# A change to a kernel

A Trainium2 kernel in raw Bass. Each change is traced through the code before it is run; then its result is given, and at the end why.

## The inputs

From the reference program:

~~~python
D_MODEL = 1024
BATCH = 1
SEQ = 512
DEPTH = 1
DEC_BATCH = 8
DEC_SEQ = 1
PAST_LEN = 4096
PAGE_SIZE = 128
N_META = 16
RET_HEADS = 4
RET_DK = 128
RET_DV = 256
RET_CHUNK = 128
MLA_HEADS = 8
Q_LORA = 384
KV_LORA = 256
NOPE_DIM = 64
ROPE_DIM = 32
QK_DIM = NOPE_DIM + ROPE_DIM
V_DIM = 64
ATTN_BLOCK = 128
D_FF = 4 * D_MODEL
ROPE_BASE = 10000.0
EPS = 1e-6
RET_QK_W = RET_HEADS * RET_DK
RET_V_W = RET_HEADS * RET_DV
MLA_V_W = MLA_HEADS * V_DIM
SPLITS = (RET_QK_W, RET_QK_W, RET_V_W, RET_V_W, Q_LORA, KV_LORA, ROPE_DIM, D_MODEL, D_MODEL)
IN_W = sum(SPLITS)
kernel_name = "retnet_mla_gated_hybrid_step"
_drawn_inputs = setup_inputs
def setup_inputs(seed: int = 0) -> dict:
    key = jax.random.key(seed)
    ks = jax.random.split(key, 22)
    n_pages = PAST_LEN // PAGE_SIZE
    used = DEC_BATCH * n_pages
    n_pool = used + max(1, used // 4)
    f32 = jnp.float32
    nrm = lambda k, shape, s: jax.random.normal(k, shape, f32) * s
    gain = lambda k, shape: 1.0 + 0.02 * jax.random.normal(k, shape, f32)
    page_table = jax.random.permutation(ks[5], n_pool)[:used].reshape(DEC_BATCH, n_pages).astype(jnp.int32)
    return {
        'x_prompt': nrm(ks[0], (BATCH, SEQ, D_MODEL), 1.0),
        'x_sample': nrm(ks[1], (DEC_BATCH, DEC_SEQ, D_MODEL), 1.0),
        'cache_ckv': nrm(ks[2], (DEPTH, n_pool, PAGE_SIZE, KV_LORA), 1.0),
        'cache_krope': nrm(ks[3], (DEPTH, n_pool, PAGE_SIZE, ROPE_DIM), 1.0),
        'state_ret': nrm(ks[4], (DEPTH, DEC_BATCH, RET_HEADS, RET_DK, RET_DV), 0.3),
        'page_table': page_table,
        'meta_tokens': nrm(ks[6], (N_META, D_MODEL), 1.0),
        'norm_mix': gain(ks[7], (DEPTH, D_MODEL)),
        'w_in': nrm(ks[8], (DEPTH, D_MODEL, IN_W), D_MODEL ** -0.5),
        'g_qa': gain(ks[9], (DEPTH, Q_LORA)),
        'w_qb': nrm(ks[10], (DEPTH, Q_LORA, MLA_HEADS * QK_DIM), Q_LORA ** -0.5),
        'g_kva': gain(ks[11], (DEPTH, KV_LORA)),
        'w_uk': nrm(ks[12], (DEPTH, KV_LORA, MLA_HEADS, NOPE_DIM), KV_LORA ** -0.5),
        'w_uv': nrm(ks[13], (DEPTH, KV_LORA, MLA_HEADS, V_DIM), KV_LORA ** -0.5),
        'g_qn': gain(ks[14], (DEPTH, QK_DIM)),
        'g_kn': gain(ks[15], (DEPTH, QK_DIM)),
        'w_ret_o': nrm(ks[16], (DEPTH, RET_V_W, D_MODEL), RET_V_W ** -0.5),
        'w_mla_o': nrm(ks[17], (DEPTH, MLA_V_W, D_MODEL), MLA_V_W ** -0.5),
        'w_out': nrm(ks[18], (DEPTH, D_MODEL, D_MODEL), D_MODEL ** -0.5),
        'norm_ffn': gain(ks[19], (DEPTH, D_MODEL)),
        'w_up': nrm(ks[20], (DEPTH, D_MODEL, D_FF), D_MODEL ** -0.5),
        'w_down': nrm(ks[21], (DEPTH, D_FF, D_MODEL), D_FF ** -0.5),
    }
def setup_inputs(seed=0):
    import zlib
    import numpy as np
    out = dict(_drawn_inputs(seed))
    spreads = {}
    factors = {'cache_ckv': 3.962,
     'cache_krope': 7.271,
     'g_qa': 8.0,
     'g_kva': 2.81,
     'g_qn': 8.0,
     'g_kn': 8.0,
     'norm_ffn': 3.236}
    for name, (base, spread) in spreads.items():
        noise = np.random.default_rng([zlib.crc32(name.encode()), seed]).standard_normal(out[name].shape)
        drawn = base * np.exp(spread * noise) if base else spread * noise
        out[name] = __import__('jax').numpy.asarray(drawn.astype(out[name].dtype))
    for name, factor in factors.items():
        out[name] = (out[name] * factor).astype(out[name].dtype)
    return out
~~~

## The kernel

This version passes the check below. Parts that the changes do not touch are left out, as marked.

~~~python
import numpy as np
import concourse.bass as bass
from concourse import mybir
F32 = mybir.dt.float32
F32R = mybir.dt.float32r
I32 = mybir.dt.int32
BF16 = mybir.dt.bfloat16
ALU = mybir.AluOpType
ACT = mybir.ActivationFunctionType
AX = mybir.AxisListType
P = 128
D = 1024
KD = D // P
N_META, SEQ = 16, 512
NPROMPT = N_META + SEQ
# ... lines 16 to 24 left out
MH, QL, KVL, ND, RD, VD = 8, 384, 256, 64, 32, 64
QK = ND + RD
# ... lines 27 to 34 left out
    at, out = 0, {}
# ... lines 36 to 48 left out
        self.nc, self.at = nc, at
# ... lines 50 to 59 left out
def rsqrt(dve, y, t, tmp, chain, at, done):
    dve.tensor_scalar(y.bitcast(I32), t.bitcast(I32), -0.5, float(0x5F3759DF), ALU.mult, ALU.add).then_inc(chain, 1)
    for n in range(3):
# ... lines 63 to 67 left out
        dve.scalar_tensor_tensor(y, tmp, 1.5, y, ALU.add, ALU.mult).then_inc(chain if n < 2 else done, 1)
def rsqrt_step(dve, i, y, t, tmp, chain, at, done):
    if i == 0:
        dve.tensor_scalar(y.bitcast(I32), t.bitcast(I32), -0.5, float(0x5F3759DF), ALU.mult, ALU.add).then_inc(chain, 1)
# ... lines 72 to 77 left out
    else:
        dve.scalar_tensor_tensor(y, tmp, 1.5, y, ALU.add, ALU.mult).then_inc(done if i == 9 else chain, 1)
def project_tokens(nc, m, ps, ring, att):
# ... lines 81 to 110 left out
    sums, means, inv = ([p(f"{x}{n}", [P, NT, MH]) for n in range(2)] for x in ("qk_sums", "qk_means", "qk_inv"))
# ... lines 112 to 125 left out
    refq, warm, inv_done, rope_step, rope_done, k_roped, stored = (
        sem("p1_" + s) for s in ("rsqrtq", "warm", "inv_done", "rope_step", "rope_done", "k_roped", "stored"))
# ... lines 128 to 131 left out
    turned = ps[1][:].rearrange("p b n -> p (b n)")[:, 0:5 * P].rearrange("p (k n) -> p k n", k=5)
    rx_ps = ps[2][:].rearrange("p b n -> p (b n)")
    def sync(sp):
# ... lines 135 to 150 left out
        for src, dp, ds in ((m.ctok, m.o_ckv_p, m.o_ckv_s), (m.krtok, m.o_kr_p, m.o_kr_s)):
            sp.dma_start(dp[0:4 * P, :].rearrange("(t p) r -> p t r", p=P), src[:, 0:4, :]).then_inc(stored, 16)
            sp.dma_start(dp[4 * P:NPROMPT, :], src[0:TAIL, 4, :]).then_inc(stored, 16)
# ... lines 154 to 160 left out
    def scalar(act):
        def z_evac(t):
            n, d = TILES[t][1], z_ps[t]
            act.wait_ge(z_done, t + 1)
            nc.scalar.activation(z1[0:n, t, 0:QL], d[0:n, 0, 0:QL], ACT.Copy, scale=rtok[0:n, t:t + 1]).then_inc(z_out, 1)
            nc.scalar.activation(z1[0:n, t, QL:W1N], d[0:n, 1, 0:W1N - QL], ACT.Copy, scale=rtok[0:n, t:t + 1]).then_inc(z_out, 1)
# ... lines 167 to 171 left out
        def turned_hi(t):
            t0, n = TILES[t]
            act.wait_ge(tr_done, t + 1)
            nc.scalar.activation(qch[:, :, t0:t0 + n], turned[:, :, 0:n], ACT.Copy).then_inc(qc_hi, 1)
        def small_hi(j):
            dst, src = ((wqh, wqr), (ukh, ukr), (uvh, uvr))[j]
            act.wait_ge(small_in[j], 16)
            nc.scalar.activation(dst[:], src[:], ACT.Copy).then_inc(sm_hi, 1)
        def q_evac(t):
            n, d = TILES[t][1], ps[3 - t % 2]
            act.wait_ge(q_done, t + 1)
            nc.scalar.activation(m.q[0:n, t, :].rearrange("p (b n) -> p b n", b=2), d[0:n, :, 0:MH * QK // 2], ACT.Copy).then_inc(q_out, 1)
# ... lines 184 to 186 left out
        def kv_evac(t):
# ... lines 188 to 190 left out
            nc.scalar.activation(m.k[0:n, t, :, 0:ND], heads, ACT.Copy).then_inc(kv_out, 1)
            nc.scalar.activation(m.v[0:n, t, :], d[0:n, 1, :], ACT.Copy).then_inc(kv_out, 1)
# ... lines 193 to 195 left out
        nc.scalar.activation(krm[:], krs[:], ACT.Copy).then_inc(warm, 1)
        act.wait_ge(gmix_in, 16)
        for k in range(KD):
            act.wait_ge(x_in[k], 16)
            nc.scalar.activation(m.xh[:, k, :], xr[:, k, :], ACT.Copy, scale=c("gmix")[:, k:k + 1]).then_inc(x_hi, 1)
            act.wait_ge(w1_in[k], 16)
            nc.scalar.activation(w1h[:, k, :], w1r[:, k, :], ACT.Copy).then_inc(w1_hi, 1)
# ... lines 203 to 215 left out
        for t in range(NT):
            n = TILES[t][1]
            nc.scalar.activation(diag[0:n, t, 0:n], c("ident")[0:n, 0:n], ACT.Copy, scale=rtok[0:n, t:t + 1]).then_inc(diag_set, 1)
# ... lines 219 to 221 left out
        nc.scalar.activation(m.rx[:], rx_ps[:, 0:T], ACT.Copy).then_inc(rx_set, 1)
# ... lines 223 to 240 left out
    def gpsimd(pool):
        pool.wait_ge(consts_in, 32)
        cs, sn = c("cos"), c("sin")
        for t, (t0, n) in enumerate(TILES):
# ... lines 245 to 252 left out
            nc.gpsimd.tensor_tensor(m.krtok[0:n, t, 16:32], rt[0:n, 2, 0, :], rt[0:n, 3, 0, :], ALU.add).then_inc(kr_done, 1)
# ... lines 254 to 258 left out
        for t, (t0, n) in enumerate(TILES):
# ... lines 260 to 270 left out
            nc.gpsimd.tensor_tensor(b, rt[0:n, 2], rt[0:n, 3], ALU.add).then_inc(rope_done, 1)
    def vector(dve):
# ... lines 273 to 276 left out
        for k in range(KD):
# ... lines 278 to 282 left out
            if k:
                dve.wait_ge(x_sq, k + 1)
                wait(dve, x_sum, k - 1)
                dve.tensor_tensor(xsum[:], xsum[:], xsq[:, k % 2, :], ALU.add).then_inc(x_sum, 1)
# ... lines 287 to 289 left out
        dve.tensor_scalar(t_tok[:, 0:4], ps[3][:, 0, 0:4], 1.0 / D, EPS, ALU.mult, ALU.add).then_inc(rms_in, 1)
        dve.tensor_scalar(t_tok[0:n4, 4:5], ps[3][0:n4, 0, 4:5], 1.0 / D, EPS, ALU.mult, ALU.add).then_inc(rms_in, 1)
# ... lines 292 to 298 left out
        def inverse_rms(i):
            a, b = GROUPS[i]
            for t in range(a, b):
                n = TILES[t][1]
                dve.wait_ge(ss_done, 2 * t + 2)
                dve.tensor_scalar(uu[0:n, t, 0:1], ss[0:n, t, 0:1], 1.0 / QL, EPS, ALU.mult, ALU.add).then_inc(t1_ready, 1)
                dve.tensor_scalar(uu[0:n, t, 1:2], ss[0:n, t, 1:2], 1.0 / KVL, EPS, ALU.mult, ALU.add).then_inc(t1_ready, 1)
# ... lines 306 to 317 left out
        def turned_lo(t):
            t0, n = TILES[t]
            dve.wait_ge(qc_hi, t + 1)
            dve.tensor_tensor(qcl[:, :, t0:t0 + n], turned[:, :, 0:n], qch[:, :, t0:t0 + n].bitcast(F32), ALU.subtract).then_inc(qc_lo, 1)
        def reduce(x, t):
            n, u = TILES[t][1], NT * x + t
            dve.wait_ge(sq_done, u + 1)
            dve.tensor_reduce(sums[x][0:n, t], sq[0:n, u % 2, :, 0:ND] if x else sq[0:n, u % 2], AX.X, ALU.add).then_inc(red_done, 1)
        def inverse(x, part):
# ... lines 327 to 329 left out
            if x:
                dve.wait_ge(krm_done, 1)
                dve.scalar_tensor_tensor(means[x][:, a:b], sums[x][:, a:b], 1.0 / QK, krm[:, a:b].unsqueeze(2).to_broadcast([P, b - a, MH]),
                                         ALU.mult, ALU.add).then_inc(mean_done, 1)
            else:
                dve.tensor_scalar(means[x][:, a:b], sums[x][:, a:b], 1.0 / QK, EPS, ALU.mult, ALU.add).then_inc(mean_done, 1)
            dve.wait_ge(mean_done, i + 1)
            rsqrt(dve, inv[x][:, a:b], means[x][:, a:b], sums[x][:, a:b], refq, RSQRT_STEPS * i, inv_done)
            dve.wait_ge(inv_done, i + 1)
# ... lines 339 to 362 left out
        dve.tensor_scalar(krm[:], krs[:], 1.0 / QK, EPS, ALU.mult, ALU.add).then_inc(krm_done, 1)
# ... lines 364 to 376 left out
    def tensor(pe):
# ... lines 378 to 385 left out
        def turn(t):
# ... lines 387 to 390 left out
            for j in range(5):
                src = qan[t % 2][0:n, j * P:(j + 1) * P] if j < 3 else m.ctok[0:n, t, (j - 3) * P:(j - 2) * P]
                mm = nc.tensor.transpose(turned[:, j, 0:n], src, c("ident")[0:n, 0:n])
# ... lines 394 to 421 left out
        for t, (t0, n) in enumerate(TILES):
            mm = nc.tensor.matmul(ps[3][0:n, 0, t:t + 1], xsum[:, t0:t0 + n], c("ones")[:, 0:1], start=True, stop=True, skip_group_check=True)
# ... lines 424 to 435 left out
        for t, (t0, n) in enumerate(TILES):
            mm = nc.tensor.matmul(rx_ps[:, t0:t0 + n], c("ones")[0:n, :], diag[0:n, t, 0:n], start=True, stop=True, skip_group_check=True)
# ... lines 438 to 464 left out
NQ = SEQ // P
STEPS = MH * (NQ + 2)
# ... lines 467 to 472 left out
class PromptAttention:
    def __init__(self, nc, m, ps, ring, z_out):
        self.nc, self.m, self.ps, self.ring, self.d_z = nc, m, ps, ring, z_out
        sem = nc.alloc_semaphore
        p = Plan(nc, m.b0)
        self.probs, self.probs_t = ([p(f"{x}{n}", shape) for n in range(2)] for x, shape in (("probs", [P, NPROMPT]), ("probs_t", [P, NQ, P])))
        self.identb, self.maskb = p("ident_b", [P, P], BF16), p("mask_b", [P, P], BF16)
        self.short, self.short_t, self.short_v = p("short_probs", [P, NQ, MH, N_META]), p("short_probs_t", [P, NQ, P]), p("short_values", [P, NQ, MH * VD])
        self.gq = p("gq", [P, 1])
        self.neg, self.total, self.inv = (p(x, [P, 4]) for x in ("neg_max", "total", "inv_total"))
# ... lines 483 to 497 stand in the diff
    def step(self, i):
        if not 0 <= i < STEPS:
            return None, None
        h, x = divmod(i, NQ + 2)
        return h, x - 2
    def normalize(self, dve, h):
        n, m = TILES[4][1], self.m
        for of, inv in zip((m.q[:].rearrange("p t (h d) -> p t h d", h=MH), m.k[:]), m.qk_inv):
# ... lines 506 to 511 stand in the diff
        ring = self.ring
        wait(sp, ring.lo_done, g - 1)
        sp.dma_start(ring.raw[g % 2][:], self.m.d_wmain[retention_tile(g)]).then_inc(ring.loaded[g % 2], 16)
    def store(self, sp, g):
        sp.wait_ge(self.half_out, 2 * g + 2)
        sp.dma_start(self.d_z[:, g, :], self.staged[:, g % 4, :]).then_inc(self.stored[g % 4], 16)
    def split_hi(self, act, g):
# ... lines 519 to 521 left out
        self.nc.scalar.activation(ring.hi[s][:], ring.raw[s][:], ACT.Copy).then_inc(ring.hi_done, 1)
# ... lines 523 to 526 left out
    def evacuate(self, dve, half):
# ... lines 528 to 531 left out
        else:
            dve.wait_ge(self.half_done, g + 1)
            if g >= 4:
                dve.wait_ge(self.stored[g % 4], 16 * (g // 4))
        at = slice(b * HT, (b + 1) * HT)
        self.nc.vector.tensor_tensor(self.staged[:, g % 4, at], self.ps[3][:, b, 0:HT], m.rx[:, at], ALU.mult).then_inc(self.half_out, 1)
    def eighth(self, pe, n):
# ... lines 539 to 542 left out
        if quarter == 0:
            pe.wait_ge(ring.lo_done, g + 1)
            wait(pe, self.half_out, half - 1)
# ... lines 546 to 549 left out
        if quarter == 3:
            mm.then_inc(ring.product if b else self.half_done, 1)
# ... lines 552 to 568 left out
    def tensor(self, pe):
        nc, m, ps, flat = self.nc, self.m, self.ps, self.flat
        ident = m.const("ident")
        def buffer_free(i):
            h, t = self.step(i - 2)
            if h is None:
# ... lines 575 to 579 left out
            else:
                pe.wait_ge(self.exp_done, NQ * h + t + 1)
        def queries(i, h):
            pe.wait_ge(self.normed, 4 * h + 2)
            for t, (t0, n) in enumerate(TILES):
                mm = nc.tensor.transpose(flat[i % 2][0:QK, t0:t0 + n], m.q[0:n, t, QK * h:QK * (h + 1)], ident[0:n, 0:n])
            mm.then_inc(self.tq, 1)
        def keys(i, h):
            pe.wait_ge(self.normed, 4 * h + 4)
            for t, (t0, n) in enumerate(TILES):
                mm = nc.tensor.transpose(flat[i % 2][0:QK, t0:t0 + n], m.k[0:n, t, h, :], ident[0:n, 0:n])
            mm.then_inc(self.tk, 1)
        def scores(i, h, t):
            to, q, k = flat[i % 2], self.qts[h % 2][0:QK, N_META + t * P:N_META + (t + 1) * P], self.kts[h % 2]
            own, end = N_META + t * P, N_META + (t + 1) * P
# ... lines 595 to 597 left out
            pe.wait_ge(self.mask_set, 2)
            for a, e in ((0, min(end, BANK)), (BANK, end)):
                if a < e:
                    nc.tensor.matmul(to[:, a:e], q, k[0:QK, a:e], start=True, stop=False)
                    a = max(a, own)
                    mm = nc.tensor.matmul(to[:, a:e], self.identb[:], self.maskb[:, a - own:e - own], start=False, stop=True)
# ... lines 604 to 620 stand in the diff
            h, t = self.step(i)
            if h is not None:
                buffer_free(i)
                if t == -2:
                    queries(i, h)
                elif t == -1:
                    keys(i, h)
                else:
                    scores(i, h, t)
# ... lines 630 to 636 stand in the diff
            h, t = self.step(i - LAG_TURN)
            if h is not None and t >= 0:
                turn(h, t)
        pe.wait_ge(self.exp_done, NQ * MH)
        pe.wait_ge(self.short_done, NQ * MH)
        for t in range(NQ):
            mm = nc.tensor.transpose(ps[0][:, 0, t * P:(t + 1) * P], self.short[:, t].rearrange("p h n -> p (h n)"), ident)
        mm.then_inc(self.short_turned, 1)
    def short_place(self, t):
        return (self.ps[0][:, 1, :], self.ps[1][:, 0, :], self.ps[1][:, 1, :], self.ps[2][:, 0, :])[t]
    def short_values(self, pe):
# ... lines 648 to 679 stand in the diff
            act.wait_ge(self.tq, h + 1)
            act.wait_ge(self.gq_done, 1)
            nc.scalar.activation(self.qts[h % 2][0:QK, :], flat[i % 2][0:QK, 0:T], ACT.Copy, scale=self.gq[0:QK, :]).then_inc(self.q_ready, 1)
            act.wait_ge(self.q_ready, h + 1)
            nc.scalar.activation(m.q_new[0:QK, h, :], self.qts[h % 2][0:QK, NPROMPT:T], ACT.Copy).then_inc(self.q_new, 1)
        def exp(i, h, t):
            u, end = NQ * h + t, N_META + (t + 1) * P
            act.wait_ge(self.max_done, u + 1)
            wait(act, self.pt_done, u - 1)
            wait(act, self.short_done, u - 1)
            wait(act, self.inv_done, u - 3)
            nc.scalar.activation(self.probs[u % 2][:, 0:end], flat[i % 2][:, 0:end], ACT.Exp, bias=self.neg[:, u % 4:u % 4 + 1],
                                 accum_out=self.total[:, u % 4:u % 4 + 1]).then_inc(self.exp_done, 1)
# ... lines 693 to 700 stand in the diff
                queries(i, h)
            if i == 0:
                nc.scalar.activation(self.identb[:], m.const("ident"), ACT.Copy).then_inc(self.mask_set, 1)
                nc.scalar.activation(self.maskb[:], m.const("mask"), ACT.Copy).then_inc(self.mask_set, 1)
# ... lines 705 to 707 left out
            if h is not None and t >= 0:
                exp(i, h, t)
            h, t = self.step(i - LAG_TURN)
            if h is not None and t >= 0:
                take_turned(h, t)
    def vector(self, dve):
        nc, m, ps, flat = self.nc, self.m, self.ps, self.flat
        dve.scalar_tensor_tensor(self.gq[0:QK, :], m.const("gqn")[0:QK, :], QK ** -0.5, m.const("gkn")[0:QK, :], ALU.mult, ALU.mult).then_inc(self.gq_done, 1)
        def keys(i, h):
# ... lines 717 to 719 left out
            dve.tensor_copy(m.k_new[0:QK, h, :], self.kts[h % 2][0:QK, NPROMPT:T]).then_inc(self.q_new, 1)
        def maximum(i, h, t):
            u, end = NQ * h + t, N_META + (t + 1) * P
            dve.wait_ge(self.s_done, u + 1)
            wait(dve, self.exp_done, u - 3)
            dve.tensor_reduce(self.neg[:, u % 4:u % 4 + 1], flat[i % 2][:, 0:end], AX.X, ALU.max, negate=True).then_inc(self.max_done, 1)
# ... lines 726 to 741 stand in the diff
            h, t = self.step(i)
            if i == 1:
                keys(i, h)
            for half in self.halves_between(eighths_after(i - 2), eighths_after(i - 1)):
# ... lines 746 to 751 left out
            elif h is not None and t >= 0:
                maximum(i, h, t)
            h, t = self.step(i - 1)
            if h is not None and t >= 0:
                invert(h, t)
# ... lines 757 to 763 stand in the diff
WQN = 4 * ND + 4
def decode_attention(nc, m, ps, ring, att, rest):
    sem = nc.alloc_semaphore
    p = Plan(nc, m.b0)
# ... lines 768 to 790 left out
    uvr = Plan(nc, m.b0 + 4 * (16 + 13) * T)("uv_raw2", [P, 2, MH * VD])
# ... lines 792 to 809 left out
    (st_step, st_turned, st_head, st_spread, sm_done, p_done, pv_done, crow_done, acc_out, lsel_done, fin_done, rl_done,
     lat_done, o_done, o_out) = (sem("p3_" + x) for x in (
         "st_step", "st_turned", "st_head", "st_spread", "sm_done", "p_done", "pv_done", "crow_done", "acc_out",
         "lsel_done", "fin_done", "rl_done", "lat_done", "o_done", "o_out"))
    c = m.const
# ... lines 815 to 820 left out
    with nc.Block(no_gpsimd_drain=True) as block:
        @block.sync
        def _(sp):
# ... lines 824 to 841 left out
            def sequence(b, x2):
                for g in range(NGR):
                    pages = table_row(NGR * b + g)
                    keys(NGR * b + g, g % 2, pages)
                    if g == 0:
                        sp.wait_ge(cv_in, 16 * NPG * b)
                        sp.wait_ge(pv_done, 1 * b)
                        new_row(b, x2)
                    values(x2, g, pages)
            for g in range(2):
# ... lines 852 to 858 stand in the diff
                att.store(sp, g)
            rest.fetch(sp, 0)
            rest.fetch(sp, 1)
            sp.wait_ge(crow_set, 1)
            new_row(0, 0)
            for g in range(2, NGR):
# ... lines 865 to 871 stand in the diff
                for x2 in (1, 0):
                    sequence(2 * twice + 2 - x2, x2)
            sequence(NB - 1, 1)
            sp.wait_ge(kr_sq, NB * NGR)
# ... lines 876 to 879 left out
            sp.wait_ge(pv_done, NB)
            sp.dma_start(uvr[:], m.d_uv).then_inc(uv_in, 16)
            def close(slot):
                if slot == 7:
                    sp.wait_ge(pv_done, NB + 1)
# ... lines 885 to 889 left out
        def _(pool):
# ... lines 891 to 909 left out
            nc.gpsimd.memset(att.short_v[:], 0.0).then_inc(att.short_set, 1)
# ... lines 911 to 917 left out
        def _(act):
            att.scalar(act)
            att.take_short(act)
            att.tail_scalar(act, 0)
            act.wait_ge(set_in, 48)
# ... lines 923 to 934 stand in the diff
                if not isinstance(b, int) or b >= 2:
                    act.wait_ge(k_done, NPG * (b - 1))
                for dst, src in ((wqh, qah), (wql, qal)):
                    for f in range(2):
                        nc.scalar.activation(of_sequence(dst, b)[:, :, f, 4 * ND:WQN], src[:, :, 4 * f:4 * f + 4, bass.ds(b, 1)].rearrange("p r h o -> p r (h o)")
                                             .bitcast(F32), ACT.Copy).then_inc(wq_done, 1)
            def hi(n, half, j, first=False):
# ... lines 942 to 944 left out
                nc.scalar.activation(cth[:, j, :], ct[:, half, j, 0:KVL], ACT.Copy).then_inc(ct_hi, 1)
            def square(n, half, j, first=False):
# ... lines 947 to 951 left out
                nc.scalar.activation(sn[:, half, j], d[:, :, 4 * ND:WQN], ACT.Copy).then_inc(k_free, 1)
            def exp(b):
                act.wait_ge(sm_done, b + 1)
                act.wait_ge(pv_done, b + 1)
                nc.scalar.activation(pall[:, :, 0:MH], s_less[:, 0:NPG, :], ACT.Exp).then_inc(p_done, 1)
                nc.scalar.activation(pself[0:1, 0:MH], s_less[0:1, NPG, :], ACT.Exp).then_inc(crow_done, 1)
            def take_acc(b):
                act.wait_ge(pv_done, b + 2)
                nc.scalar.activation(accs[:], acc_ps[:, 0:KVL + 1], ACT.Copy).then_inc(acc_out, 1)
            def group(b, g, half, closes=False, first=False, final=False):
                n = NGR * b + g
                for j in range(GP):
# ... lines 964 to 969 left out
                    if j == 2:
# ... lines 971 to 973 left out
                        nc.scalar.activation(kt[:], turn_ps, ACT.Copy).then_inc(kt_done, 1)
# ... lines 975 to 1005 left out
        def _(dve):
# ... lines 1007 to 1016 left out
            dve.wait_ge(att.q_new, 2 * MH)
            for j in range(GP):
                dve.tensor_copy(qrope[RD * j:RD * j + RD, :, j, :], m.q_new[ND:QK].rearrange("p h b -> p b h")).then_inc(rope_set, 1)
            dve.tensor_tensor(prod[0:QK], m.q_new[0:QK].rearrange("p h b -> p b h"), m.k_new[0:QK].rearrange("p h b -> p b h"),
# ... lines 1021 to 1040 left out
            def sums(n, g, j):
                dve.wait_ge(sq_done, 4 * n + j + 1)
                to = ssq[:, GP * g + j, :] if isinstance(g, int) else ssq[:, bass.ds(GP * g + j, 1), :].rearrange("p o h -> p (o h)")
                dve.tensor_reduce(to, k2[:, j].rearrange("p b h d -> p (b h) d"), AX.X, ALU.add).then_inc(red_done, 1)
            def gather(n, g, half, b):
                four = slice(GP * g, GP * g + GP) if isinstance(g, int) else bass.ds(GP * g, GP)
                dve.wait_ge(kr_sq, n + 1)
                dve.tensor_reduce(kr4[:, four], kr2[:], AX.X, ALU.add).then_inc(kred, 1)
                dve.wait_ge(k_free, 4 * n + 4)
                dve.wait_ge(rope_done, n + 1)
                dve.tensor_tensor(sraw[:, bass.ds(b % 2, 1), four, :].rearrange("p o g h -> p (o g) h"), sn[:, half].rearrange("p g b h -> p g (b h)"),
                                  rope_ps[half].rearrange("p (g h) -> p g h", g=GP), ALU.add).then_inc(rope_free, 1)
            def norms(b):
                dve.wait_ge(kred, NGR * (b + 1))
                dve.tensor_scalar(kr4[:], kr4[:], 1.0 / QK, EPS, ALU.mult, ALU.add).then_inc(norm, 1)
                dve.wait_ge(norm, CH * b + 1)
                dve.wait_ge(red_done, NPG * (b + 1))
                dve.scalar_tensor_tensor(t3[:], ssq[:], 1.0 / QK, kr4[:].unsqueeze(2).to_broadcast([P, NPG, MH]), ALU.mult, ALU.add).then_inc(norm, 1)
# ... lines 1059 to 1071 left out
            def max_of_heads(b):
# ... lines 1073 to 1075 left out
                dve.tensor_scalar(mdiag[:], c("ident")[0:MH, 0:MH], mcol[:], None, ALU.mult).then_inc(st_head, 1)
# ... lines 1077 to 1106 left out
                        l_parts(b - 1)
                    if closes and (g, j) == (5, 3):
                        latent(b - 1)
                gather(n, g, half, b)
# ... lines 1111 to 1117 stand in the diff
            for b in range(1, NB - 1):
                for g in range(NGR):
                    group(b, g, g % 2, closes=True)
# ... lines 1121 to 1145 left out
            def output():
                dve.wait_ge(o_done, 1)
                dve.tensor_copy(m.ot[:, :, NPROMPT:T], acc_ps[:, 0:MH // 2 * NB].rearrange("p (k b) -> p k b", b=NB)).then_inc(o_out, 1)
            rest.vector(dve, close)
        @block.tensor
        def _(pe):
# ... lines 1152 to 1155 left out
            pe.wait_ge(att.q_new, 2 * MH)
            for r in range(2):
                for h in range(MH):
                    mm = nc.tensor.matmul(ab_ps[:, (r * MH + h) * NB:(r * MH + h + 1) * NB], ukt[0:ND, h, r * P:(r + 1) * P],
# ... lines 1160 to 1174 stand in the diff
                pe.wait_ge(ct_lo, 4 * n + j + 1)
                if not first or j >= 2:
                    pe.wait_ge(k_free, 4 * n + j - 1)
                for f in range(2):
# ... lines 1179 to 1183 left out
            def turn_rope(n, half, first=False):
# ... lines 1185 to 1187 left out
                nc.tensor.transpose(turn_ps, krc[:].rearrange("p g r -> p (g r)"), c("ident")).then_inc(kr_turned, 1)
            def rope(n, b, half, early=False):
                pe.wait_ge(kt_done, n + 1)
                if early:
                    pe.wait_ge(att.half_out, 32)
# ... lines 1193 to 1196 left out
            def values(b, x2, turn):
# ... lines 1198 to 1200 left out
                for g in range(NGR):
                    for j in range(GP):
                        nc.tensor.matmul(acc_ps[32 * j:32 * j + 32, 0:KVL + 1], pall[:, GP * g + j, :], cv[x2][:, GP * g + j, :],
                                         start=(g == 0), stop=False, skip_group_check=True)
# ... lines 1205 to 1207 left out
                nc.tensor.matmul(acc_ps[0:32, 0:KVL + 1], pself[:], crow[:, x2, :], start=False, stop=False, skip_group_check=True).then_inc(pv_done, 1)
            def turn_max(b):
                pe.wait_ge(st_step, 2 * b + 2)
                nc.tensor.transpose(st_ps[0:MH, 0:P], mx[:], c("ident")).then_inc(st_turned, 1)
# ... lines 1212 to 1214 left out
            def finish(b):
                pe.wait_ge(lsel_done, b + 1)
                for r in range(2):
                    nc.tensor.matmul(fin_ps[:, r * MH:(r + 1) * MH], accs[:, r * P:(r + 1) * P], c("sel"), start=True, stop=True,
                                     skip_group_check=True)
                nc.tensor.matmul(fin_ps[:, 2 * MH:3 * MH], c("ones"), lsel[:], start=True, stop=True,
                                 skip_group_check=True).then_inc(fin_done, 1)
# ... lines 1222 to 1264 left out
            def output():
                pe.wait_ge(lat_done, NB + 1)
                pe.wait_ge(uv_in, 16)
                for h in range(MH):
                    for r in range(2):
                        mm = nc.tensor.matmul(acc_ps[64 * (h % 2):64 * (h % 2) + VD, (h // 2) * NB:(h // 2 + 1) * NB],
                                              uvr[:, r, h * VD:(h + 1) * VD], lat[:, r, :, h], start=(r == 0), stop=(r == 1),
                                              skip_group_check=True)
# ... lines 1273 to 1288 left out
def wait(engine, semaphore, value):
    if not isinstance(value, int) or value > 0:
        engine.wait_ge(semaphore, value)
# ... lines 1292 to 1300 left out
class Chain:
    def __init__(self, nc, ps, ring, stages, sp_end=None, ahead=False, lead=1, then=None):
        self.nc, self.ps, self.ring, self.stages, self.sp_end, self.ahead, self.lead, self.then = nc, ps, ring, stages, sp_end, ahead, lead, then
# ... lines 1304 to 1307 left out
        for stage, after in zip(self.stages, self.stages[1:] + [self.then]):
# ... lines 1309 to 1317 left out
    def hi(self, act, stage, i, s):
# ... lines 1319 to 1321 left out
        self.nc.scalar.activation(ring.hi[s][:, 0:nk, :], ring.raw[s][:, 0:nk, :], ACT.Copy).then_inc(ring.hi_done, 1)
# ... lines 1323 to 1333 left out
    def sync(self, sp, more=None):
# ... lines 1335 to 1338 left out
        for stage, after in self.each():
            if stage.sp_start:
                stage.sp_start(sp)
            lead = self.lead if stage is self.stages[0] else 1
            for i in range(1, lead):
                for s in range(2):
                    self.fetch(sp, stage, i, s, ring.base + 2 * i + s)
                    if more and stage is self.stages[0]:
# ... lines 1347 to 1357 left out
    def scalar(self, act, more=None):
        def pair(stage, i, later):
            for s in range(2):
# ... lines 1361 to 1364 left out
                if more and stage is self.stages[0] and isinstance(i, int) and i < self.lead:
# ... lines 1366 to 1369 left out
        for stage, after in self.each():
            if stage.act_start:
                stage.act_start(act)
            lead = self.lead if stage is self.stages[0] else 1
# ... lines 1374 to 1390 left out
        for stage, after in self.each():
# ... lines 1392 to 1399 left out
    def tensor(self, pe, before=None, more=None):
        nc, ring, ps = self.nc, self.ring, self.ps
        def pair(stage, i, before=None):
# ... lines 1403 to 1420 left out
        for stage, after in self.each():
# ... lines 1422 to 1430 left out
        for stage, after in self.each():
# ... lines 1432 to 1446 left out
class GatedRetention:
    def __init__(self, nc, m, ps, ring, z_in, v_new, after):
        self.nc, self.m, self.ps, self.ring, self.d_z, self.d_v, self.after = nc, m, ps, ring, z_in, v_new, after
# ... lines 1450 to 1466 left out
        (self.rot_in, self.sw_in, self.rot_t, self.rotated, self.tok_turned, self.qd_done, self.tok_out, self.sc_done, self.sm_done,
         self.u_done, self.s_done, self.o_done, self.o_out, self.sq_done, self.sd_in, self.masks, self.grown, self.snew,
         self.refine, self.y_done, self.on_done, self.back, self.xr_done, self.xr_hi, self.xr_lo, self.st_out, self.sn_out,
         self.ss_set, self.eps_done, self.half_done, self.half_out, self.sig_done, self.silu_done, self.gate_done, self.z_in, self.v_out, self.vb_in, self.quad_done, self.quad_out) = (sem("ret_" + x) for x in (
# ... lines 1471 to 1541 left out
    def tensor(self, pe, close, half_free, keys_free):
        nc, m, ps, ring, rows, starts = self.nc, self.m, self.ps, self.ring, self.rows, self.starts
        kr, qr, ident = self.kr, self.qr, m.const("ident")
        NO = NT + 1
        def gate(slot, quarter):
            g, b = divmod(slot, 2)
            s = g % 2
            if quarter == 0:
# ... lines 1550 to 1552 left out
                wait(pe, self.half_out, slot - 1)
# ... lines 1554 to 1557 left out
            if quarter == 3:
                mm.then_inc(ring.product if b else self.half_done, 1)
# ... lines 1560 to 1578 left out
        def scores(h, t):
            n, t0 = rows[t], starts[t]
            to = self.score_place(t)
# ... lines 1582 to 1589 left out
            nc.tensor.matmul(to[0:n, 0:n], kr[:, t0:t0 + n], qr[:, t0:t0 + n], start=True, stop=True,
                             skip_group_check=True).then_inc(self.sc_done, 1)
            pe.wait_ge(self.tok_out, self.copies * h + 2 * t + 2)
            nc.tensor.matmul(to[:, P:P + DV], self.kd[0:n, t, :], self.vt[0:n, t, :], start=True, stop=True,
                             skip_group_check=True).then_inc(self.u_done, 1)
# ... lines 1595 to 1607 left out
        def new_outputs(h):
# ... lines 1609 to 1611 left out
            for b in range(NB):
                at = 32 * (b % 4)
                mm = nc.tensor.matmul(ps[2][at:at + 32, NT % 2, 0:DV], self.qm[:, b, :], self.sd[:, b, :], start=(b < 4), stop=(b >= 4),
                                      skip_group_check=True)
            mm.then_inc(self.quad_done, 1)
        def sum_quarters(h):
            pe.wait_ge(self.quad_out, h + 1)
            nc.tensor.matmul(ps[2][0:NB, NT % 2, 0:DV], m.const("sel"), self.quads[:], start=True, stop=True).then_inc(self.o_done, 1)
# ... lines 1620 to 1657 left out
    def split_hi(self, act, g):
# ... lines 1659 to 1664 left out
        self.nc.scalar.activation(ring.hi[s][:], ring.raw[s][:], ACT.Copy).then_inc(ring.hi_done, 1)
# ... lines 1666 to 1672 left out
    def scalar(self, act, close):
        nc, m, ps, ring, rows = self.nc, self.m, self.ps, self.ring, self.rows
        NO = NT + 1
        def sigmoid(g):
            act.wait_ge(self.half_out, 2 * g + 2)
# ... lines 1678 to 1683 left out
        def tokens(h, t):
            n = rows[t]
            act.wait_ge(self.tok_turned, NO * h + t + 1)
            if t < NT:
                decay = 2 * h + (t == NT - 1)
                nc.scalar.activation(self.kd[0:n, t, :], ps[0][0:n, t % 2, 0:P], ACT.Copy,
                                     scale=m.const("kdecay")[0:n, decay:decay + 1]).then_inc(self.tok_out, 1)
                nc.scalar.activation(self.vt[0:n, t, :], ps[0][0:n, t % 2, P:3 * P], ACT.Copy).then_inc(self.tok_out, 1)
            else:
                wait(act, self.v_out, 16 * h)
                nc.scalar.activation(self.vdt[:], ps[0][0:NB, t % 2, P:3 * P], ACT.Copy).then_inc(self.tok_out, 1)
        def grow(h):
            act.wait_ge(self.sd_in, 16 * h + 16)
            nc.scalar.activation(self.sd[:], self.sd[:], ACT.Copy, scale=m.const("gamma")[:, 3 * h + 2:3 * h + 3]).then_inc(self.grown, 1)
        def take(h, t):
            n = rows[t]
            act.wait_ge(self.o_done, NO * h + t + 1)
            nc.scalar.activation(self.osb[0:n, t, :], ps[2][0:n, t % 2, 0:DV], ACT.Copy).then_inc(self.o_out, 1)
# ... lines 1702 to 1747 left out
        nc, m, ps, ring, rows, starts = self.nc, self.m, self.ps, self.ring, self.rows, self.starts
# ... lines 1749 to 1952 left out
def feed_forward(nc, m, ps, ring):
# ... lines 1954 to 1962 left out
    scaled, y_done, y_out = (sem("ff_" + s) for s in ("scaled", "y_done", "y_out"))
# ... lines 1964 to 1966 left out
    ms_done, mean_done, inv_done = (sem("ff_" + s) for s in ("ms_done", "mean_done", "inv_done"))
# ... lines 1968 to 2024 left out
class Memory:
# ... lines 2026 to 2036 left out
        self.q_new, self.k_new = p("q_new", [P, MH, NB]), p("k_new", [P, MH, NB])
        self.xh, self.xl = p("x_hi", [P, KD, T], F32R), p("x_lo", [P, KD, T], F32R)
        self.ot_at = p.at
        self.ot = p("o_mla", [P, MH * VD // P, T])
# ... lines 2041 to 2043 left out
        p.at = self.small_end
# ... lines 2045 to 2060 left out
    def const(self, name):
        at, n = CONST[name]
        return self.consts[:, at:at + n]
def program(nc, d):
    m = Memory(nc, d)
    ps = [nc.alloc_psum_tensor(f"ps{i}", [P, 2, BANK], F32) for i in range(4)]
    ring = Ring(nc, m)
    z = nc.dram_tensor("z_scratch", [P, 4 * RH, T], F32, kind="Internal").ap()
    att = PromptAttention(nc, m, ps, ring, z)
# ... lines 2070 to 2084 left out
        at, n = CONST[name]
# ... lines 2086 to 2133 left out
        at, n = CONST[name]
# ... lines 2135 to 2159 left out
~~~

## The check

Each version is built for the chip and then run in the instruction-level simulator with its race detector on. The run must end, and the outputs must be finite and agree with the reference within bounds. A version can fail by a data race, a semaphore race, a deadlock, NaN or inf, wrong values, a read of memory that it has not written, or a refusal by the build. The simulator fills memory that was never written with NaN and refuses most reads of bytes that still belong to an earlier tile. The race detector takes semaphore waits and drains, with what follows from them, as order. Queue order serves between TensorE's matmuls and transposes, except in the row-tile case below; on another engine it does not order a compute instruction's write after an earlier compute instruction's read, whatever the distance. It also counts as data races, when nothing orders them, two engines on one PSUM bank and 32-partition quadrant, reads included; two matmuls from different row tiles of one tiling mode into one bank and quadrant; and two Pool instructions in which different Q7 cores both read or both write the same 16 partitions, the cores being counted from each operand's start partition. A wait on an engine's compute instruction covers its earlier compute instructions. Most reads of SBUF or PSUM bytes last written under another tensor's name are refused, padding included.

## Change 1, to the kernel above

~~~diff
--- before.py
+++ after.py
@@ -483,15 +483,15 @@
         assert p.at <= m.q_at
         p = Plan(nc, m.v_end)
         self.qts, self.kts = ([p(f"{x}t_head{n}", [P, T]) for n in range(2)] for x in "qk")
-        self.o_tok = p("o_mla_tok", [P, NQ, MH * VD])
+        self.even_t = p("probs_t_even", [P, NQ * (NQ + 1) // 2, P])
         assert p.at <= m.setup_at
         self.staged = Plan(nc, m.staged_at)("z_staged", [P, 4, T])
         (self.tq, self.tk, self.q_ready, self.k_ready, self.s_done, self.max_done, self.exp_done, self.inv_done, self.pt_done,
-         self.pt_out, self.pv_done, self.pv_out, self.gq_done, self.q_new, self.half_done, self.half_out, self.ot_turned,
-         self.ot_out, self.mask_set, self.short_set, self.short_in, self.short_done, self.short_turned, self.short_out, self.short_summed,
+         self.pt_out, self.pv_done, self.pv_out, self.gq_done, self.q_new, self.half_done, self.half_out, self.scaled,
+         self.mask_set, self.short_set, self.short_in, self.short_done, self.short_turned, self.short_out, self.short_summed,
          self.short_added, self.normed) = (sem("p2_" + x) for x in (
              "tq", "tk", "q_ready", "k_ready", "s_done", "max_done", "exp_done", "inv_done", "pt_done", "pt_out", "pv_done", "pv_out",
-             "gq_done", "q_new", "half_done", "half_out", "ot_turned", "ot_out", "mask_set", "short_set", "short_in", "short_done", "short_turned", "short_out", "short_summed",
+             "gq_done", "q_new", "half_done", "half_out", "scaled", "mask_set", "short_set", "short_in", "short_done", "short_turned", "short_out", "short_summed",
              "short_added", "normed"))
         self.stored = [sem(f"p2_stored{n}") for n in range(4)]
         self.flat = [ps[x][:].rearrange("p b n -> p (b n)") for x in range(2)]
@@ -506,6 +506,8 @@
             for rows, a, b in ((P, 0, 4), (n, 4, NT)):
                 part = of[0:rows, a:b, h, :]
                 self.nc.vector.tensor_tensor(part, part, inv[0:rows, a:b, h].unsqueeze(2).to_broadcast([rows, b - a, QK]), ALU.mult).then_inc(self.normed, 1)
+    def turned(self, h, t):
+        return self.probs_t[t % 2] if h % 2 else self.even_t[:, t * (t + 1) // 2:(t + 1) * (t + 2) // 2, :]
     def halves_between(self, before, after):
         return range(before // 4, after // 4)
     def fetch(self, sp, g):
@@ -604,17 +606,19 @@
             mm.then_inc(self.s_done, 1)
         def turn(h, t):
             u = NQ * h + t
-            pe.wait_ge(self.exp_done, u + 1)
+            pe.wait_ge(self.scaled, u + 1)
             wait(pe, self.pt_out, u)
             for j in range(t + 1):
                 mm = nc.tensor.transpose(ps[2][:, 0, j * P:(j + 1) * P], self.probs[u % 2][:, j * P:(j + 1) * P], ident)
             mm.then_inc(self.pt_done, 1)
         def values(h, t):
-            u = NQ * h + t
-            pe.wait_ge(self.pt_out, u + 1)
-            wait(pe, self.pv_out, u)
+            v = NQ * (h // 2) + t
+            pe.wait_ge(self.pt_out, NQ * h + t + 1)
+            wait(pe, self.pv_out, v)
             for j in range(t + 1):
-                mm = nc.tensor.matmul(ps[2][:, 1, 0:VD], self.probs_t[u % 2][:, j, :], m.v[:, j, VD * h:VD * (h + 1)], start=(j == 0), stop=(j == t))
+                for x in (h - 1, h):
+                    mm = nc.tensor.matmul(ps[2][VD * (x % 2):VD * (x % 2) + VD, 1, 0:P], m.v[:, j, VD * x:VD * (x + 1)], self.turned(x, t)[:, j, :],
+                                          start=(j == 0), stop=(j == t), skip_group_check=True)
             mm.then_inc(self.pv_done, 1)
         for i in range(ROUNDS):
             parts = list(range(max(eighths_after(i - 1), LEAD), eighths_after(i)))
@@ -630,7 +634,7 @@
             for n in parts[:1]:
                 self.eighth(pe, n)
             h, t = self.step(i - LAG_VALUES)
-            if h is not None and t >= 0:
+            if h is not None and t >= 0 and h % 2:
                 values(h, t)
             for n in parts[1:]:
                 self.eighth(pe, n)
@@ -648,32 +652,25 @@
         pe.wait_ge(self.short_out, 1)
         pe.wait_ge(self.short_in, 16 * MH)
         pe.wait_ge(self.pt_out, NQ * MH)
-        for t in range(NQ):
-            self.nc.tensor.matmul(self.short_place(t), self.short_t[:, t, :], self.short_v[:, t, :], start=True, stop=True).then_inc(self.short_summed, 1)
+        for p in range(NQ):
+            for t in range(NQ):
+                mm = self.nc.tensor.matmul(self.short_place(p)[:, t * P:(t + 1) * P], self.short_v[:, t, p * P:(p + 1) * P], self.short_t[:, t, :],
+                                           start=True, stop=True, skip_group_check=True)
+            mm.then_inc(self.short_summed, 1)
     def take_short(self, act):
         act.wait_ge(self.short_turned, 1)
         self.nc.scalar.activation(self.short_t[:].rearrange("p t n -> p (t n)"), self.ps[0][:, 0, :], ACT.Copy).then_inc(self.short_out, 1)
     def add_short(self, dve):
-        dve.wait_ge(self.pv_out, NQ * MH)
-        for t in range(NQ):
-            dve.wait_ge(self.short_summed, t + 1)
-            self.nc.vector.tensor_tensor(self.o_tok[:, t, :], self.o_tok[:, t, :], self.short_place(t), ALU.add).then_inc(self.short_added, 1)
+        dve.wait_ge(self.pv_out, NQ * MH // 2)
+        for p in range(NQ):
+            dve.wait_ge(self.short_summed, p + 1)
+            at = self.m.ot[:, p, N_META:NPROMPT]
+            self.nc.vector.tensor_tensor(at, at, self.short_place(p), ALU.add).then_inc(self.short_added, 1)
     def load_short(self, sp):
         sp.wait_ge(self.short_set, 1)
         for h in range(MH):
             sp.dma_start(self.short_v[N_META * h:N_META * (h + 1), :, VD * h:VD * (h + 1)],
                          self.m.v[0:N_META, 1:NT, VD * h:VD * (h + 1)]).then_inc(self.short_in, 16)
-    def turn_out(self, pe, t):
-        pe.wait_ge(self.short_added, NQ)
-        wait(pe, self.ot_out, t)
-        for k in range(NQ):
-            mm = self.nc.tensor.transpose(self.ps[2][:, 0, k * P:(k + 1) * P], self.o_tok[:, t, k * P:(k + 1) * P], self.m.const("ident"))
-        mm.then_inc(self.ot_turned, 1)
-    def take_out(self, act, t):
-        m = self.m
-        act.wait_ge(self.ot_turned, t + 1)
-        self.nc.scalar.activation(m.ot[:, :, N_META + t * P:N_META + (t + 1) * P], self.ps[2][:, 0, :].rearrange("p (k n) -> p k n", k=NQ),
-                                  ACT.Copy).then_inc(self.ot_out, 1)
     def scalar(self, act):
         nc, m, ps, flat = self.nc, self.m, self.ps, self.flat
         def queries(i, h):
@@ -693,8 +690,9 @@
         def take_turned(h, t):
             u = NQ * h + t
             act.wait_ge(self.pt_done, u + 1)
-            wait(act, self.pv_done, u - 1)
-            nc.scalar.activation(self.probs_t[u % 2][:, 0:t + 1, :], ps[2][:, 0, 0:(t + 1) * P].rearrange("p (j n) -> p j n", n=P), ACT.Copy).then_inc(self.pt_out, 1)
+            wait(act, self.pv_done, NQ * (h // 2) + t - 1 if h % 2 else NQ * (h // 2 - 1) + t + 1)
+            to = self.probs_t[t % 2][:, 0:t + 1, :] if h % 2 else self.turned(h, t)
+            nc.scalar.activation(to, ps[2][:, 0, 0:(t + 1) * P].rearrange("p (j n) -> p j n", n=P), ACT.Copy).then_inc(self.pt_out, 1)
         for i in range(ROUNDS):
             h, t = self.step(i)
             if t == -2:
@@ -726,16 +724,15 @@
         def invert(h, t):
             u = NQ * h + t
             dve.wait_ge(self.exp_done, u + 1)
-            wait(dve, self.pv_out, u - 3)
+            wait(dve, self.scaled, u - 3)
             dve.reciprocal(self.inv[:, u % 4:u % 4 + 1], self.total[:, u % 4:u % 4 + 1]).then_inc(self.inv_done, 1)
             dve.wait_ge(self.inv_done, u + 1)
             a = (t + 1) * P
             dve.tensor_scalar(self.short[:, t, h, :], self.probs[u % 2][:, a:a + N_META], self.inv[:, u % 4:u % 4 + 1], None, ALU.mult).then_inc(self.short_done, 1)
+            dve.tensor_scalar(self.probs[u % 2][:, 0:a], self.probs[u % 2][:, 0:a], self.inv[:, u % 4:u % 4 + 1], None, ALU.mult).then_inc(self.scaled, 1)
         def take_values(h, t):
-            u = NQ * h + t
-            dve.wait_ge(self.inv_done, u + 1)
-            dve.wait_ge(self.pv_done, u + 1)
-            dve.tensor_scalar(self.o_tok[:, t, VD * h:VD * (h + 1)], ps[2][:, 1, 0:VD], self.inv[:, u % 4:u % 4 + 1], None, ALU.mult).then_inc(self.pv_out, 1)
+            dve.wait_ge(self.pv_done, NQ * (h // 2) + t + 1)
+            dve.tensor_copy(m.ot[:, h // 2, N_META + t * P:N_META + (t + 1) * P], ps[2][:, 1, 0:P]).then_inc(self.pv_out, 1)
         for half in range(LEAD // 4):
             self.evacuate(dve, half)
         for i in range(ROUNDS):
@@ -757,7 +754,7 @@
             if t == 0 and h + 1 < MH:
                 self.normalize(dve, h + 1)
             h, t = self.step(i - LAG_VALUES)
-            if h is not None and t >= 0:
+            if h is not None and t >= 0 and h % 2:
                 take_values(h, t)
 GP = 4
 NGR = NPG // GP
@@ -852,7 +849,7 @@
                 keys(g, g % 2, table_row(g), first=True)
             att.load_short(sp)
             att.sync(sp)
-            sp.wait_ge(att.pv_out, NQ * MH)
+            sp.wait_ge(att.pv_out, NQ * MH // 2)
             for g in range(2):
                 values(0, g, table_row(g))
             for g in range(14, 16):
@@ -865,7 +862,7 @@
                 pages = table_row(g)
                 keys(g, g % 2, pages)
                 values(0, g, pages)
-            sp.wait_ge(att.ot_turned, NQ)
+            sp.wait_ge(att.short_added, NQ)
             for n in range(4):
                 sp.wait_ge(att.stored[n], 64)
             with sp.Fori(0, NB // 2 - 1) as twice:
@@ -923,12 +920,9 @@
             for x in range(2):
                 for f in range(2):
                     nc.scalar.activation(wqh[:, x, :, f, 0:4 * ND], ukr[:, :, 4 * ND * f:4 * ND * (f + 1)], ACT.Copy).then_inc(uk_hi, 1)
-            att.take_out(act, 0)
             att.tail_scalar(act, 2)
             act.wait_ge(ab_out, 1)
             nc.scalar.activation(qah[:], qa[:], ACT.Copy).then_inc(ab_hi, 1)
-            for t in range(1, NQ):
-                att.take_out(act, t)
             act.wait_ge(ab_lo, 1)
             act.wait_ge(zeroed, 9)
             def place_q(b):
@@ -1111,7 +1105,7 @@
             with dve.Fori(0, NGR // 2) as pair:
                 for half in range(2):
                     group(0, 2 * pair + half, half)
-            dve.wait_ge(att.ot_turned, NQ)
+            dve.wait_ge(att.short_added, NQ)
             for n in range(4):
                 dve.wait_ge(att.stored[n], 64)
             dve.memset(cv[1][:, :, KVL:KVL + 1], 1.0).then_inc(ones_odd, 1)
@@ -1160,15 +1154,12 @@
                                           m.q_new[0:ND, h, :], start=True, stop=True, skip_group_check=True)
             mm.then_inc(ab_done, 1)
             att.tail_tensor(pe, 1)
-            att.turn_out(pe, 0)
+            pe.wait_ge(att.short_added, NQ)
             pe.wait_ge(rope_set, 5)
             nc.tensor.matmul(fin_ps[:, 0:NB * MH], c("ones")[0:QK, :], prod[0:QK].rearrange("p b h -> p (b h)"),
                              start=True, stop=True).then_inc(new_done, 1)
             for s in range(2, TAIL_HALVES):
                 att.tail_tensor(pe, s)
-                if s - 1 < NQ:
-                    att.turn_out(pe, s - 1)
-            pe.wait_ge(att.ot_out, NQ)
             pe.wait_ge(ab_out, 1)
             nc.tensor.matmul(acc_ps[:, 0:NB], c("ones"), c("sel"), start=True, stop=True).then_inc(pv_done, 1)
             def page(n, b, j, first=False):
~~~

### Trace

1. The hunks in order.
 - Plan: `o_tok` [P,4,512] becomes `even_t` [P,10,P]. Semaphores `ot_turned` and `ot_out` go, `scaled` comes.
 - `turned(h,t)`: picks `probs_t[t%2]` for odd heads, a slice of `even_t` for even ones.
 - PE `turn` waits on `scaled`. `values` handles two heads and writes [64,128] halves of `ps[2]` bank 1.
 - PE loop: `values` only for odd h.
 - `short_values`, `add_short`: transposed result, into `m.ot`. `turn_out` and `take_out` go.
 - ACT `take_turned`: new `pv_done` counts and destinations.
 - DVE `invert`: scales `probs` in place. `take_values` copies PSUM to `m.ot`, odd h only.
 - SP: `pv_out` count halved; `ot_turned` becomes `short_added`.
 - DVE and PE in decode: the same replacements; ACT loses its `take_out` calls and PE its `ot_out` wait.

2. Space. `o_tok` took 4*512*4 = 8192 bytes per partition, `even_t` 10*128*4 = 5120. The assertion against `m.setup_at` has more room. Even slots for t=0..3 are 0:1, 1:3, 3:6, 6:10, which do not overlap, each t+1 blocks long.

3. Are the two halves in bank 1 legal and separate? Head x writes partitions `VD * (x % 2)`, so 0-63 and 64-127. For h=1, t=1 the order is (j0,x0,start), (j0,x1,start), (j1,x0), (j1,x1). The Trainium skill's PSUM page limits a start's clear to the bank and the quadrants written, so x1's start leaves x0's bits set in quadrants 0-1. Contraction is 128 rows in both, so there is a single row tile and queue order serves. The output is V^T P^T, [64 d, 128 queries]. Rows 64*(h%2)+d of slice h//2 match the layout that `output` uses for the sample columns (`acc_ps[64 * (h % 2)...]`, `h // 2`). Closed.

4. `pv_done` counts. Pair p, tile t is value 4p+t+1.
 - `values` waits `pv_out` at v=4p+t: every previous copy from bank 1. `take_values` waits 4p+t+1. Both match.
 - Odd h in `take_turned`: `NQ * (h // 2) + t - 1`. h=1: -1, 0, 1, 2. At t=2 buffer 0 was read by (h=1,t=0), value 1. h=3, t=0: 3, which is pair 0, t=2, the last reader of buffer 0. h=3, t=1: 4, which is pair 0, t=3. h=7, t=3: 14, pair 3, t=1. All exact.
 - Even h: h=0 gives -3..0, no wait. h=2, t=0: 1; t=3: 4. h=6, t=3: 12. Each is the previous pair's read of that slot. Exact.

5. Can these waits close a cycle? The lags' values are left out. The old wait demanded values of u-2, two steps back inside a head, and the odd t=2 case still asks the same distance. The odd t=0 case asks for (h-2,2), ten steps back; the even case asks for (h-1,t), six steps back. Both are looser. `scaled` of step i-1 is issued in DVE round i after `maximum(i)`, whose scores PE issues in round i before its `turn`. Even a turn lag of 1 closes without a cycle.

6. In-place scaling. `short` reads columns a:a+16 and `scaled` rewrites 0:a, so the two are disjoint. `dve.wait_ge(self.inv_done, u + 1)` precedes both. Could `scaled` of u overwrite what an earlier instruction still reads? Exp of u waits `pt_done` u-1 (turn of u-2 done) and `short_done` u-1, and `invert` waits `exp_done` u+1. The reciprocal's overwrite of `inv[u%4]` waits `scaled` u-3, which means u-4's scaling is done, with the earlier `short` read covered. At u=4 the value is 1. `turn` waits `scaled` u+1, so it sees scaled probabilities. The sum in `total` comes from exp before scaling. Normalisation happens exactly once, because `take_values` is now a plain copy.

7. Short part. For p, t: stationary `short_v[:, t, p*P:(p+1)*P]`, [128 (h n), 128 d], moving `short_t[:, t, :]`, [128, 128 queries], output columns t*P of a whole bank. Four starts in one bank clear bits and not data, and nothing accumulates, so earlier columns survive. `short_v` is block diagonal after the memset, so rows of head h reach only columns of head h. `mm.then_inc(self.short_summed, 1)` after t=3 covers the four, and `add_short` waits p+1. Slice `N_META:NPROMPT` is 512 wide, equal to a bank. One input is PSUM and one SBUF, legal on VectorE. `pv_out` 16 is 4 pairs by 4 tiles, so the copies into `m.ot` have landed before the in-place add. The bank with p=3, `ps[2]` bank 0, was last read by ACT, covered by `pt_out` 32.

8. `m.ot` is now written much earlier. Does anything else live there? `Memory` gives it its own place after `xl`. `staged` has the same size, but the old `take_out(act, 0)` ran while tail halves still used `staged`, so they must be apart. Phase 1's and the setup loads' addresses are left out; the prefetched key pages stay live past the old `take_out`, so they cannot lie there either. The meta columns 0:16 are untouched both before and after. What phase 1 keeps near `ot_at` is not visible, and no fault is shown.

9. Removed waits on SP and DVE: `ot_turned` 4 used to cover PE work up to the last `turn_out`, including the `ab_ps` matmuls and the `prod` matmul. `short_added` 4 does not. Is `cv[1]` then filled too early? Both places also wait `stored[n]` 64. Store 15 waits `half_out` 32, whose evacuation follows the last tail matmul on PE, after the ab and `prod` matmuls. The old chain also covered ACT's `qah` copy through `ot_out`. DVE reaches its memset after group 0..7 of sequence 0, whose work needs PE pages with weights ACT placed after `qah`. SP's `keys` for groups up to 7 reuse two slots and so follow consumed pages. Covered, with slot waits left out.

10. Removed waits on ACT: `qah` is now preceded by `ab_out` without the `ot_turned` wait of `take_out(act, 0)`. `ab_out` depends on `ab_done`, and the old PE `turn_out` likewise needed `short_added` in this stretch. The increment line is left out; if DVE posts it after `add_short`, it covers everything in attention. The old `o_tok` readers after this point no longer exist, and the last reader of `even_t` is the final `values`, before `short_turned` on PE's queue, which ACT waits on in `take_short`. The buffers under ACT's writes are therefore free even without `ab_out`, except `short_t` and `short_v`, for which `ab_done` comes from PE matmuls after the short ones if those are issued first, a placement left out.

11. Removed `ot_out` on PE: it guarded ACT's reads of `ps[2]` bank 0, which are gone. `pe.wait_ge(att.short_added, NQ)` stands before the `fin_ps` matmul and covers DVE's reads of all four short banks and of bank 1. ACT's read of `ps[0]` bank 0 was waited by `short_out`. It stands where `turn_out(pe, 0)` waited the same value, so no new cycle appears.

12. SP `pv_out` 16: the last copy follows the last `values`, which followed `pt_out` 32, so `probs`, `probs_t`, `qts` and `kts` are finished with before `cv[0]` loads. The final count is 16, so the wait is reachable.

13. Weighing: counts, layout, bank use and normalisation all check. The riskiest new access is the early DVE write into `m.ot` together with the reuse of `even_t` by ACT; the latter is closed by `NQ * (h // 2 - 1) + t + 1`. Left-out addresses around `m.ot` and the order around `ab_out` leave a small doubt. The forecast is a pass.

Verdict before the run: it passes the check (chance of passing: 82 in 100).

### Result

The version passed the check. It also gave the right result on a Trainium2 chip.

## Why change 1 passed

A near version deadlocked:

~~~text
DeadlockException: Deadlock detected!
simulate(): machine quiescent with 7 timeline(s) still parked — deadlock:
  The program has branches, so an instruction said to be still to come may never run.
  Core 0: SP is stuck at I-1612 (TensorLoad, kernel.py:826): p2_pv_out (Sem118) is 16 and must be >= 32. Everything found on this core that adds to it has run; DVE I-9306 (TensorCopy, kernel.py:735) is the last in program order.
  Core 0: ACT is stuck at I-20611 (FusedRegOps, just before kernel.py:939): p3_ct_in0_0 (Sem207) is 16 and must be >= 32. SP I-1774 (DMACopy, kernel.py:833) would add 16, but comes 49 instructions after I-1612, where SP is stuck; 14 more instructions would add to it.
[cut]
~~~

From that version to this one:

~~~diff
--- before.py
+++ after.py
@@ -850,5 +850,5 @@
             att.load_short(sp)
             att.sync(sp)
-            sp.wait_ge(att.pv_out, NQ * MH)
+            sp.wait_ge(att.pv_out, NQ * MH // 2)
             for g in range(2):
                 values(0, g, table_row(g))
~~~

`values` and `take_values` now run only under `h is not None and t >= 0 and h % 2`. Odd heads 1, 3, 5, 7 with four tiles each give 16 increments of `pv_out`, where the old code gave 32. The rule comes from the code: a wait must ask for no more than its increments can supply. SP's `sp.wait_ge(att.pv_out, NQ * MH // 2)` asks for 16, which arrives when the last `tensor_copy` into `m.ot` has completed.

The near version differs only here, with `NQ * MH`. Its message says `p2_pv_out` "is 16 and must be >= 32" and that everything that adds to it has run, a DVE `TensorCopy` last. ACT then waits on `p3_ct_in0_0`, whose next 16 would come from an SP `DMACopy` behind I-1612.

The slot counts changed in step with this. Odd heads wait `NQ * (h // 2) + t - 1`, so h=3, t=0 waits for 3, the last reader of `probs_t[0]`. Even heads wait `NQ * (h // 2 - 1) + t + 1`, so h=2, t=0 waits for 1, the reader of that `even_t` slot.

Each half of `ps[2]` bank 1 keeps its own sum, because the PSUM skill page says that a first matmul clears bits only in the quadrants it writes.

The trace in hindsight. The forecast was right. Step 12 decided the point that the near version broke: "The final count is 16, so the wait is reachable", resting on step 7's 4 pairs by 4 tiles. Steps 8, 9 and 10 rested partly on left-out lines: the addresses around `m.ot`, the key-page slot waits, and where `ab_done` and `ab_out` stand. The simulator pass shows no race or overwrite there that the check detects. The reported chip run gave the right result, but by itself it proves no ordering.

To carry over. When a change makes a producer run for only some loop trips, recount that semaphore's total and compare it with every wait on it, including waits in another engine's block far from the loop.
